# A change to a kernel

A Trainium2 kernel in raw Bass. Each change is traced through the code before it is run; then its result is given, and at the end why.

## The inputs

From the reference program:

~~~python
D_MODEL = 1024
BATCH = 1
SEQ = 256
DEPTH = 2
HEAD_DIM = 64
ROPE_THETA = 10000.0
Q_BLOCK = 128
MLA_HEADS = 4
MLA_NOPE = 64
MLA_ROPE = 32
MLA_V = 64
MLA_Q_LORA = 256
MLA_KV_LORA = 128
MOBA_HEADS = 6
MOBA_BLOCK = 256
MOBA_TOPK = 3
MOBA_Q_CHUNK = 32
DIL_HEADS = 6
DIL_PAIRS = ((128, 1), (512, 4), (2048, 16))
MLA_W = MLA_HEADS * MLA_V
MOBA_W = MOBA_HEADS * HEAD_DIM
DIL_W = DIL_HEADS * HEAD_DIM
MIX_W = MLA_W + MOBA_W + DIL_W
SPLITS = (MLA_Q_LORA, MLA_KV_LORA, MLA_ROPE, 3 * MOBA_W, 3 * DIL_W)
N_IN = sum(SPLITS)
N_EXPERTS = 64
N_GROUPS = 8
EXP_PER_GROUP = N_EXPERTS // N_GROUPS
TOP_K = 2
D_EXPERT = 256
MOE_BLOCK = 128
ALPHA = (2 * DEPTH) ** 0.25
BETA = (8 * DEPTH) ** -0.25
LN_EPS = 1e-5
RMS_EPS = 1e-6
kernel_name = "hymba_mla_moba_dilated_grouped_moe"
_drawn_inputs = setup_inputs
def setup_inputs(seed: int = 0) -> dict:
    key = jax.random.key(seed)
    ks = jax.random.split(key, 17)
    def nrm(k, shape, scale):
        return jax.random.normal(k, shape, jnp.float32) * scale
    x = nrm(ks[0], (BATCH, SEQ, D_MODEL), 1.0)
    col = jnp.concatenate([
        jnp.ones((MLA_Q_LORA + MLA_KV_LORA + MLA_ROPE + 2 * MOBA_W,), jnp.float32),
        jnp.full((MOBA_W,), BETA, jnp.float32),
        jnp.ones((2 * DIL_W,), jnp.float32),
        jnp.full((DIL_W,), BETA, jnp.float32)])
    w_in = nrm(ks[1], (DEPTH, D_MODEL, N_IN), D_MODEL ** -0.5) * col
    mla_q_norm = 1.0 + nrm(ks[2], (DEPTH, MLA_Q_LORA), 0.02)
    mla_w_uq = nrm(ks[3], (DEPTH, MLA_Q_LORA, MLA_HEADS * (MLA_NOPE + MLA_ROPE)), MLA_Q_LORA ** -0.5)
    mla_kv_norm = 1.0 + nrm(ks[4], (DEPTH, MLA_KV_LORA), 0.02)
    kv_col = jnp.tile(jnp.concatenate([jnp.ones((MLA_NOPE,), jnp.float32), jnp.full((MLA_V,), BETA, jnp.float32)]), MLA_HEADS)
    mla_w_ukv = nrm(ks[5], (DEPTH, MLA_KV_LORA, MLA_HEADS * (MLA_NOPE + MLA_V)), MLA_KV_LORA ** -0.5) * kv_col
    w_out = nrm(ks[6], (DEPTH, MIX_W, D_MODEL), MIX_W ** -0.5 * BETA)
    ln1_g = 1.0 + nrm(ks[7], (DEPTH, D_MODEL), 0.02)
    ln1_b = nrm(ks[8], (DEPTH, D_MODEL), 0.02)
    router_w = nrm(ks[9], (D_MODEL, N_EXPERTS), D_MODEL ** -0.5)
    router_b = nrm(ks[10], (N_EXPERTS,), 0.01)
    moe_w1 = nrm(ks[11], (DEPTH, N_EXPERTS, D_MODEL, D_EXPERT), D_MODEL ** -0.5)
    moe_w3 = nrm(ks[12], (DEPTH, N_EXPERTS, D_MODEL, D_EXPERT), D_MODEL ** -0.5)
    moe_w2 = nrm(ks[13], (DEPTH, N_EXPERTS, D_EXPERT, D_MODEL), D_EXPERT ** -0.5 * BETA)
    ln2_g = 1.0 + nrm(ks[14], (DEPTH, D_MODEL), 0.02)
    ln2_b = nrm(ks[15], (DEPTH, D_MODEL), 0.02)
    return {"x": x, "w_in": w_in, "mla_q_norm": mla_q_norm, "mla_w_uq": mla_w_uq,
            "mla_kv_norm": mla_kv_norm, "mla_w_ukv": mla_w_ukv, "w_out": w_out,
            "ln1_g": ln1_g, "ln1_b": ln1_b, "router_w": router_w, "router_b": router_b,
            "moe_w1": moe_w1, "moe_w3": moe_w3, "moe_w2": moe_w2,
            "ln2_g": ln2_g, "ln2_b": ln2_b}
def setup_inputs(seed=0):
    import zlib
    import numpy as np
    out = dict(_drawn_inputs(seed))
    spreads = {}
    factors = {'mla_q_norm': 8.0, 'mla_kv_norm': 8.0}
    for name, (base, spread) in spreads.items():
        noise = np.random.default_rng([zlib.crc32(name.encode()), seed]).standard_normal(out[name].shape)
        drawn = base * np.exp(spread * noise) if base else spread * noise
        out[name] = __import__('jax').numpy.asarray(drawn.astype(out[name].dtype))
    for name, factor in factors.items():
        out[name] = (out[name] * factor).astype(out[name].dtype)
    return out
~~~

## The kernel

This version passes the check below. Parts that the changes do not touch are left out, as marked.

~~~python
import numpy as np
DEPTH, SEQ, DM = 2, 256, 1024
P = 128
NT = SEQ // P
ROPE_THETA = 10000.0
MLA_HEADS, NOPE, ROPE, VDIM = 4, 64, 32, 64
Q_LORA, KV_LORA = 256, 128
HEADS, HD = 6, 64
GW = HEADS * HD
N_IN = Q_LORA + KV_LORA + ROPE + 6 * GW
QK = NOPE + ROPE
DC = DM // P
NE, NG, EPG, FE, TOP_K = 64, 8, 8, 256, 2
BLK = 32
NB = P // BLK
BATCHES = NE // NB
MAX_ROUNDS = SEQ // BLK
ALPHA = (2 * DEPTH) ** 0.25
LN_EPS, RMS_EPS = 1e-5, 1e-6
NEG = -1e30
BIG = 2.0 ** 127
SK = P + SEQ
C0 = Q_LORA + KV_LORA + ROPE
W13, W2 = 2 * DC * FE, 2 * DM
IN_COLS = [(0, C0)] + [(C0 + i * GW, GW) for i in range(6)]
# ... lines 26 to 31 stand in the diff
    r = np.arange(P)
    parts["ident"] = np.eye(P)
    parts["before"] = (r[:, None] < r[None, :])
    parts["ones"] = np.ones((P, P))
    parts["fold"] = (r[:, None] % BLK == np.arange(BLK)[None, :])
    parts["slot"] = np.broadcast_to(1 + np.arange(BLK), (P, BLK))
    for name, dim in (("64", HD), ("32", ROPE)):
        inv = np.float32(ROPE_THETA) ** (-np.arange(0, dim, 2, dtype=np.float32) / np.float32(dim))
        ang = np.arange(SEQ, dtype=np.float32)[:, None] * inv.astype(np.float32)[None, :]
        for fn, v in (("cos", np.cos(ang)), ("sin", np.sin(ang)), ("nsin", -np.sin(ang))):
            parts[fn + name] = v.reshape(NT, P, dim // 2).transpose(1, 0, 2).reshape(P, -1)
    q = np.broadcast_to(r[:, None] + P, (P, SEQ))
    k = np.broadcast_to(np.arange(SEQ), (P, SEQ))
# ... lines 45 to 48 left out
    parts["thresholds"] = np.broadcast_to(BLK * np.arange(1, MAX_ROUNDS), (P, MAX_ROUNDS - 1))
# ... lines 50 to 55 left out
def program(nc, a, consts, const_at, out):
# ... lines 57 to 66 left out
    w2 = a["moe_w2"].rearrange("l e (p c) d -> (l e) p (c d)", c=2)
# ... lines 68 to 70 left out
    with ctx:
# ... lines 72 to 80 left out
        w2_mem = sb("w2_odd", NB * W2)
# ... lines 82 to 87 left out
        w2_slots = [w2_views(w2_even), w2_views(w2_mem)]
# ... lines 89 to 142 left out
        scatter = part(NT * P)
        gate, pos = [part(NT * NE).rearrange("p (t e) -> p t e", t=NT) for i in range(2)]
        eg, hn = partial[:, 0, 0:FE], partial[:, 0, FE:2 * FE]
        hT = partial[:, 1, 0:2 * P].rearrange("p (c s) -> p c s", c=2)
        y_rows = moe_mem[:, 2 * 2 * FE:2 * 2 * FE + DM]
# ... lines 148 to 160 left out
        def const(name, lo=0, hi=None):
# ... lines 162 to 170 left out
        stats = small[:, 20:56].rearrange("p (t i s) -> p t i s", t=NT, i=3)
# ... lines 172 to 181 left out
        bank = [ctx.enter_context(nc.psum_tensor(f"bank{i}", [P, 512], F)) for i in range(8)]
# ... lines 183 to 186 left out
        Y = [[bank[4 + 2 * t + n] for n in range(2)] for t in range(NT)]
        class Signal:
            def __init__(self, name, per_layer=0, start=0):
                self.sem, self.per_layer = ctx.enter_context(nc.semaphore(name)), per_layer
                self.start = start
# ... lines 192 to 194 left out
        x_loaded = [Signal(f"x_loaded{t}") for t in range(NT)]
        stored = Signal("stored")
        half_in = Signal("block_0_first_half_in", 16)
        block_in = [Signal(f"block_{b}_in", (32 if b else 16)) for b in range(7)]
        w_out_in = [Signal(f"w_out_half{h}_in", 16) for h in range(2)]
        mla_w_in = Signal("mla_weights_in", 8 * 16)
        ln_in = [Signal(f"ln{turn + 1}_scales_in", 2 * 16) for turn in range(2)]
        w13_in = [[Signal(f"w13_{parity}_in{k}") for k in range(NB)] for parity in ("even", "odd")]
        w2_in = [[Signal(f"w2_{parity}_in{k}") for k in range(NB)] for parity in ("even", "odd")]
# ... lines 204 to 229 left out
        first_mid, first_mid_sb = Signal("first_batch_mid", 1), Signal("first_batch_mid_sb", 1)
        gathered = Signal("gathered_first_half"), Signal("gathered_second_half")
        part_psum, part_dve, part_act = Signal("part_psum", start=2 * NB), Signal("part_dve"), Signal("part_act")
        gu_psum, eg_ok, hn_ok = Signal("gu_psum"), Signal("eg_ok"), Signal("hn_ok")
        gated_ok, scT_psum, scT_sb = Signal("gated_ok"), Signal("scT_psum"), Signal("scT_sb")
        hT_psum, hT_sb = Signal("hT_psum"), Signal("hT_sb")
# ... lines 236 to 247 stand in the diff
        def plain(eng):
            eng.sem_inc(passed.sem, 1)
        def batches_before(eng, base):
            return eng.snap(base, min_val=0, max_val=DEPTH * BATCHES * MAX_ROUNDS)
        def start_batches(eng, base, l):
            after(eng, l, routed, 1)
            plain(eng)
            m = eng.value_load(iters[0:1, 0:1], min_val=BATCHES - 2, max_val=BATCHES * MAX_ROUNDS - 2)
            return m, batches_before(eng, base)
        ln_gb = ln1_gb, ln2_gb
        def load_ln(eng, l, turn):
            for j, v in enumerate("gb"):
                eng.dma_start(ln_gb[turn][:, j, :], a[f"ln{turn + 1}_{v}"][l].partition_broadcast(P)
                              ).then_inc(ln_in[turn].sem, 16)
        block = ctx.enter_context(nc.Block())
        @block.sync
        def _(sp):
# ... lines 265 to 267 left out
            for l in range(DEPTH):
# ... lines 269 to 275 left out
                def load_w13(e, k, parity):
                    for m, w in enumerate((w1, w3)):
                        sp.dma_start(w13_slots[parity][k][:, m, :, :].rearrange("p c f -> p (c f)"),
                                     w[l * NE + e * NB + k]).then_inc(w13_in[parity][k].sem, 16)
                def load_w2(e, k, parity):
                    sp.dma_start(w2_slots[parity][k].rearrange("p c d -> p (c d)"),
                                 w2[l * NE + e * NB + k]).then_inc(w2_in[parity][k].sem, 16)
                b0 = batches_before(sp, base)
                sp.wait_ge(part_psum.sem, b0 * NB + (part_psum.start - NB))
                load_block(0)
                if l == 0:
# ... lines 287 to 292 stand in the diff
                                 source.rearrange("p (h d) -> p h d", h=MLA_HEADS)[:, :, dims]).then_inc(mla_w_in.sem, 16)
                for c in range(2):
                    uq = a["mla_w_uq"][l, c * P:(c + 1) * P, :]
                    load_latent(uq_plain[:, c, :], uq, slice(0, NOPE))
                    load_latent(uq_turned[:, c, :], uq, slice(NOPE, QK))
# ... lines 298 to 320 left out
                load_ln(sp, l, 0)
# ... lines 322 to 328 left out
                load_w2(1, 2, 1)
# ... lines 330 to 332 left out
                for k in range(3):
                    load_w2(0, k, 0)
# ... lines 335 to 337 left out
                load_w2(0, 3, 0)
# ... lines 339 to 342 left out
                load_w2(1, 1, 1)
                after(sp, l, z_psum, 2)
                load_w2(1, 0, 1)
                m, b0 = start_batches(sp, base, l)
                def load_first(j, back, e, parity):
                    for k in range(NB):
                        sp.wait_ge(part_psum.sem, (b0 + j) * NB + (part_psum.start + k + 1 - back))
                        plain(sp)
                        load_w13(e, k, parity)
                def load_batch(j, back, e, parity):
                    load_first(j, back, e, parity)
                    sp.wait_ge(y2_psum.sem, (b0 + j) + (y2_psum.start + 1 - back // NB))
# ... lines 355 to 358 left out
                load_w2(1, 3, 1)
                sp.wait_ge(y2_psum.sem, b0 + (2 + y2_psum.start + 1 - 2))
                plain(sp)
                for k in range(NB):
                    load_w2(2, k, 0)
                load_batch(3, 2 * NB, 3, 1)
                for k in range(NB):
                    load_w2(3, k, 1)
                with sp.Fori(4, m, 2) as j_even:
                    for parity in range(2):
                        j = j_even + parity
                        load_batch(j, 2 * NB, j & (BATCHES - 1), parity)
                        for k in range(NB):
                            load_w2(j & (BATCHES - 1), k, parity)
                load_batch(m, 2 * NB, BATCHES - 2, 0)
# ... lines 374 to 389 stand in the diff
                cols = slice(h * 512, (h + 1) * 512)
                sp.dma_start(x_out[:, t, cols], x[:, t, cols]).then_inc(stored.sem, 16)
            sp.wait_ge(stored.sem, 4 * 16)
        @block.gpsimd
        def _(pool):
# ... lines 395 to 398 left out
            for l in range(DEPTH):
                def powers(i, lo, n):
                    after(pool, l, pow_in, i + 1)
                    nc.gpsimd.tensor_tensor(rstd[:, lo:lo + n], ms[:, lo:lo + n], const("minus_half", 0, n),
# ... lines 403 to 409 left out
                def plink(ins):
                    steps[0] += 1
                    ins.then_inc(pool_step.sem, 1)
                    after(pool, l, pool_step, steps[0])
                def by_column(v, h):
                    return r_cols[:, v, 4 * h:4 * h + 4].unsqueeze(2).broadcast_to([P, 4, NE])
                def total(first, out):
                    plink(first)
                    a0 = fold_mem[0]
                    plink(pt(a0[:, 0:2, :], a0[:, 0:2, :], a0[:, 2:4, :], ALU.add))
                    return pt(out, a0[:, 0, :], a0[:, 1, :], ALU.add)
                for h in range(2):
                    last = pt(fold_mem[h], router[:, 4 * h:4 * h + 4, :], by_column(1, h), ALU.mult)
                plink(last)
                plink(total(pt(fold_mem[0], fold_mem[0], fold_mem[1], ALU.add), fold_mem[1][:, 0, :]))
                for h in range(2):
                    last = pt(router[:, 4 * h:4 * h + 4, :], router[:, 4 * h:4 * h + 4, :], by_column(0, h), ALU.mult)
                plink(last)
                total(pt(fold_mem[0], router[:, 0:4, :], router[:, 4:8, :], ALU.add), fold_mem[0][:, 0, :]).then_inc(sums_ok.sem, 1)
# ... lines 429 to 438 left out
                for h in range(2):
                    cols = slice(h * 512, (h + 1) * 512)
                    pt(x[:, 1, cols], x[:, 1, cols], ln1_gb[:, 1, cols], ALU.add).then_inc(x1_ready.sem, 1)
# ... lines 442 to 447 left out
            pt(x[:, 0, quarter], x[:, 0, quarter], ln2_gb[:, 0, quarter], ALU.mult).then_inc(pool_step.sem, 1)
            pool.wait_ge(pool_step.sem, DEPTH * POOL_STEPS + 1)
            pt(x[:, 0, quarter], x[:, 0, quarter], ln2_gb[:, 1, quarter], ALU.add).then_inc(out_pool.sem, 1)
        @block.tensor
        def _(pe):
            for sig in (part_psum, y2_psum, y_added):
                pe.sem_inc(sig.sem, sig.start)
            base = pe.alloc_register("pe_batches")
            pe.reg_mov(base, 0)
            mm = nc.tensor.matmul
            def keep_warm(n, where=bank[3]):
                for i in range(n):
                    mm(where[:, 0:P], ident, ident, start=True, stop=True)
# ... lines 461 to 465 left out
            for l in range(DEPTH):
                def transpose_x(t):
                    for h in range(2):
# ... lines 469 to 473 left out
                        for c in range(4):
                            to = bank[2 * h + c // 2] if l and t == 0 else bank[2 * t + h]
# ... lines 476 to 770 left out
                mm(rank[:, 0:NE], const("before"), key[:, 0, :], start=True, stop=True,
                   skip_group_check=True)
# ... lines 773 to 785 left out
                def gather_first(t):
                    nc_ = nrm[t].rearrange("p (d c) -> p c d", c=DC)
                    for c in range(DC):
                        to, o = (bank[2], c * P) if c < 4 else (bank[3], (c - 4) * P) if c < 6 else (rank, (c - 4) * P)
# ... lines 790 to 798 left out
                mm(rank[:, NE:2 * NE], const("before"), key[:, 1, :], start=False, stop=True,
                   skip_group_check=True).then_inc(rank_psum.sem, 1)
                for t in range(NT):
                    last = mm(bank[0][:, 2 * NE:3 * NE], const("ones"), key[:, t, :], start=t == 0, stop=t == 1)
# ... lines 803 to 807 left out
                def gather(b):
# ... lines 809 to 811 left out
                    for c in range(DC):
                        for t in range(NT):
                            last = mm(bank[2 + c // 4][:, c % 4 * P:(c % 4 + 1) * P], xc[:, t, c, :],
# ... lines 815 to 817 left out
                def batch(j, parity, last_of_all):
                    b = b0 + (j + parity)
                    pe.wait_ge(xg_dve.sem, b + 1)
                    for k in range(NB):
                        if last_of_all and k == NB - 1:
                            keep_warm(6)
                        pe.wait_ge(w13_in[parity][k].sem, (b0 + j) * 16 + 32)
                        w = w13_slots[parity][k]
                        if k >= 2:
                            pe.wait_ge((part_dve if k % 2 == 0 else part_act).sem, b * 2 + 1)
                        for c in range(DC):
# ... lines 829 to 831 left out
                            last = mm(bank[k % 2][BLK * q:BLK * (q + 1), :], xg[:, c, BLK * k:BLK * (k + 1)],
                                      w[:, :, c, :], start=c < 4, stop=c >= 4)
                        last.then_inc(part_psum.sem, 1)
                    pe.wait_ge(part_dve.sem, b * 2 + 2)
                    pe.wait_ge(part_act.sem, b * 2 + 2)
                    for k in range(NB):
                        last = mm(bank[0][BLK * k:BLK * (k + 1), :], const("fold"), partial[:, k, :],
                                  start=True, stop=True)
                    last.then_inc(gu_psum.sem, 1)
                    pe.wait_ge(gated_ok.sem, b + 1)
                    for t in range(NT):
                        last = nc.tensor.transpose(bank[1][:, t * P:(t + 1) * P], gated[:, t, :], ident)
                    last.then_inc(scT_psum.sem, 1)
# ... lines 845 to 909 stand in the diff
                    batch(j, 1, False)
                batch(m, 0, False)
                batch(m, 1, True)
                if l < DEPTH - 1:
                    keep_warm(4)
                pe.reg_add(base, base, m + 2)
        @block.vector
        def _(v):
            base = v.alloc_register("dve_batches")
            v.reg_mov(base, 0)
            tt, ts, stt = nc.vector.tensor_tensor, nc.vector.tensor_scalar, nc.vector.scalar_tensor_tensor
# ... lines 921 to 923 left out
            def link(ins):
                steps[0] += 1
                ins.then_inc(dve_step.sem, 1)
                v.wait_ge(dve_step.sem, steps[0])
            for l in range(DEPTH):
                def signal(ins, sig, n):
                    ins.then_inc(sig.sem, 1)
                    after(v, l, sig, n)
                def copy_xT(t):
# ... lines 933 to 938 left out
                    for h, cols in ((0, (0, 1)), (1, (0, 1))) if t == 0 else ((0, (0, 1, 2, 3)),):
                        after(v, l, xT_psum, 2 * t + h + 1)
                        for c in cols:
                            last = ts(xT[:, 4 * h + c, t * P:(t + 1) * P], bank[2 * h if t == 0 else 2][:, c * P:(c + 1) * P],
                                      n2_cols[:, 0, 4 * h + c:4 * h + c + 1], n2_cols[:, 1, 4 * h + c:4 * h + c + 1],
                                      ALU.mult, ALU.add)
                        last.then_inc(xT_dve.sem, 1)
                def finish_rows(t):
                    after(v, l, xT_psum, 2 * t + 2)
                    after(v, l - 1, ln_in[1], 32)
                    for v_, op in ((0, ALU.mult), (1, ALU.add)):
# ... lines 950 to 985 left out
                def weight_sum(p, n):
                    b00, b10 = [w_blk[2 * p + 1][:, half, :] for half in (lower, upper)]
                    b01, b11 = [w_blk[2 * p + 2][:, half, :] for half in (lower, upper)]
                    if n == 1:
                        after(v, l, block_in[2 * p + 1], 32)
                        after(v, l, block_in[2 * p + 2], 32)
                        ins = tt(t_sum[p][0], b01, b00, ALU.subtract)
                    elif n == 2:
                        ins = tt(t_sum[p][1], b11, t_sum[p][0], ALU.subtract)
                    elif n == 3:
                        ins = tt(b01, b11, b01, ALU.subtract)
                    else:
                        after(v, l, prod, 7 * p + 2)
                        ins = tt(b10, b10, t_sum[p][1], ALU.subtract)
# ... lines 1000 to 1022 left out
                ts(ms[:, 2:4], sumsq[:, 2:4], 1.0 / KV_LORA, RMS_EPS, ALU.mult, ALU.add).then_inc(pow_in.sem, 1)
# ... lines 1024 to 1049 left out
                def mask(n):
                    scale = (QK if n < MLA_HEADS else HD) ** -0.5
# ... lines 1052 to 1055 left out
                    for t, (lo, hi) in enumerate(((0, P), (P, SK))):
                        last = nc.vector.tensor_tensor_reduce(
                            out=probs[n % PROBS][:, lo:hi], in0=score_bank[n if n < MLA_HEADS else n % 2][:, lo:hi],
                            in1=const(mask, P if t == 0 else 0, SEQ),
                            scale=-scale, scalar=3e38, op0=ALU.add, op1=ALU.min,
# ... lines 1061 to 1123 left out
                stt(out=router, in0=bank[7][:, 0:NE].unsqueeze(1).broadcast_to([P, DC, NE]), scalar=-1.0 / DM, in1=router,
                    op0=ALU.mult, op1=ALU.add).then_inc(router_ok.sem, 1)
                nc.vector.tensor_copy(logit_bias, bank[7][:, NE:2 * NE]).then_inc(logit_bias_ok.sem, 1)
# ... lines 1127 to 1136 left out
                def moments(t, o, eps, parts=2):
                    link(nc.vector.bn_aggr(mean_var[:, t, :], stats[:, t, 0:parts, :].rearrange("p i s -> p (i s)")))
                    ts(ms[:, o:o + 1], mean_var[:, t, 1:2], eps, None, ALU.add).then_inc(pow_in.sem, 1)
# ... lines 1140 to 1146 left out
                def stretch(turn, t, ready, halves=(0, 1)):
                    o = 4 + 2 * turn + t
                    after(v, l, pow_out, 2 + 2 * turn + t)
                    for h in halves:
                        cols = slice(h * 512, (h + 1) * 512)
                        stt(out=x[:, t, cols], in0=x[:, t, cols], scalar=rstd[:, o:o + 1], in1=ln_gb[turn][:, 1, cols],
                            op0=ALU.mult, op1=ALU.add).then_inc(ready.sem, 1)
# ... lines 1154 to 1201 left out
                def weigh(e, b):
# ... lines 1203 to 1207 left out
                    ts(here, here, -float(BLK), None, ALU.add).then_inc(gated_ok.sem, 1)
# ... lines 1209 to 1234 left out
                b0 = batches_before(v, base)
                place(1).then_inc(chosen_ok.sem, 1)
                v.wait_ge(chosen_ok.sem, b0 + 1)
                after(v, l, rank_psum, 3)
                link(nc.vector.tensor_reduce(red[:, 0:1], bank[0][:, 2 * NE:3 * NE], X, ALU.max))
                link(ts(v1[:, 0, 0:MAX_ROUNDS - 1], const("thresholds"), red[:, 0:1], None, ALU.is_lt))
                link(nc.vector.tensor_reduce(red[:, 1:2], v1[:, 0, 0:MAX_ROUNDS - 1], X, ALU.add))
                signal(ts(iters[:, :], red[:, 1:2], float(BATCHES), float(BATCHES - 2), ALU.mult, ALU.add), routed, 1)
# ... lines 1243 to 1245 left out
                v.wait_ge(gathered[0].sem, b0 + 1)
                for c in range(4):
                    last = ts(xg[:, c, :], bank[2][:, c * P:(c + 1) * P], g_cols[:, 0, c:c + 1], g_cols[:, 1, c:c + 1],
                              ALU.mult, ALU.add)
                last.then_inc(xg_dve.sem, 1)
                v.wait_ge(gathered[1].sem, b0 + 1)
                after(v, l, first_mid_sb, 1)
                for c in (6, 7):
                    last = ts(xg[:, c, :], bank[1][:, (c - 4) * P:(c - 3) * P], g_cols[:, 0, c:c + 1],
                              g_cols[:, 1, c:c + 1], ALU.mult, ALU.add)
                last.then_inc(xg_act.sem, 1)
                m, b0 = start_batches(v, base, l)
                def batch(j, last_of_all, e_next, first=False):
                    b = b0 + j
# ... lines 1260 to 1262 left out
                    if not last_of_all and not first:
                        choose_next()
                    for k in (0, 2):
                        if k == 2:
                            after(v, l, x1_ready, 2)
                        v.wait_ge(part_psum.sem, b * NB + (part_psum.start + k + 1))
                        nc.vector.tensor_copy(partial[:, k, :], bank[k % 2][:, :]).then_inc(part_dve.sem, 1)
                        if first and k == 0:
                            stretch(0, 0, x0_ready, (1,))
                            weights(1)
# ... lines 1273 to 1315 stand in the diff
                batch(0, False, 1, first=True)
                with v.Fori(1, m) as j:
                    batch(j, False, (j + 1) & (BATCHES - 1))
                batch(m, False, BATCHES - 1)
                batch(m + 1, True, None)
                v.reg_add(base, base, m + 2)
                b1 = batches_before(v, base)
                def deviation(t):
# ... lines 1324 to 1342 stand in the diff
                    center(1, 1, lambda h: Y[1][h][:, :])
                    stretch(1, 1, out_dve)
                    stretch(1, 0, out_dve, (0,))
        @block.scalar
        def _(act):
            base = act.alloc_register("act_batches")
            act.reg_mov(base, 0)
            fn = nc.scalar.activation
            act.dma_start(CT[:, 0:P], consts[:, 0:P]).then_inc(ident_in.sem, 16)
            act.wait_ge(small_set.sem, 1)
            def copy(dst, src):
                return fn(dst, src, ACT.Copy)
            copy(small[:, 8:16], small[:, 0:8])
            for l in range(DEPTH):
                def copy_xT(t, g, n):
                    after(act, l, xT_psum, n)
                    copy(xT[:, 4 * g:4 * g + 4, t * P:(t + 1) * P],
                         bank[2 * t + g][:, :].rearrange("p (c t) -> p c t", c=4)).then_inc(xT_act.sem, 1)
                def take_x(t):
                    if l == 0:
                        after(act, l, xT_psum, 2 * t + 2)
                        copy(xT[:, 4:8, t * P:(t + 1) * P], bank[2 * t + 1][:, :].rearrange("p (c t) -> p c t", c=4)
                             ).then_inc(xT_act.sem, 2 - t)
                        return
                    for h, cols in ((0, (2, 3)), (1, (2, 3))) if t == 0 else ((1, (0, 1, 2, 3)),):
                        after(act, l, xT_psum, 2 * t + h + 1)
                        for c in cols:
                            last = fn(xT[:, 4 * h + c, t * P:(t + 1) * P],
                                      bank[2 * h + 1 if t == 0 else 3][:, c * P:(c + 1) * P], ACT.Identity,
                                      scale=n2_cols[:, 0, 4 * h + c:4 * h + c + 1],
                                      bias=n2_cols[:, 1, 4 * h + c:4 * h + c + 1])
                        last.then_inc(xT_act.sem, 1)
                def normalise(l, t, halves=(0, 1)):
                    after(act, l, shift_ok, t + 1)
                    for h in halves:
                        fn(x[:, t, h * 512:(h + 1) * 512], Y[t][h][:, :], ACT.Identity,
                           scale=rstd[:, 6 + t:7 + t], bias=shift[:, t:t + 1]).then_inc(n2_ready.sem, 1)
                def take_roped(i, dst, t):
                    after(act, l, ropT_psum, i + 1)
                    copy(dst[:, :, t * P:(t + 1) * P],
                         turn_bank[i][:, 0:GW].rearrange("p (i t) -> p i t", i=3)).then_inc(ropT_sb.sem, 1)
                def copy_bank(p, n):
# ... lines 1385 to 1387 left out
                    copy(w_blk[2 * p + 1][:, n - 1, :], q_bank[p][:, 0:GW]).then_inc(copied.sem, 1)
# ... lines 1389 to 1395 left out
                def take_turned(i):
                    for z in range(2):
# ... lines 1398 to 1400 left out
                        copy(probsT[z], pT_bank[z][:, 0:SK]).then_inc(pT_sb.sem, 1)
                def take_output(i):
                    after(act, l, o_psum, i + 1)
                    copy(oT[:, i, :], o_bank[:, 0:SEQ]).then_inc(o_sb.sem, 1)
# ... lines 1405 to 1408 left out
                for t in range(NT):
                    after(act, l, h_psum, t + 1)
                    copy(c0[:, t, :], bank[t][:, 0:C0]).then_inc(h_act.sem, 1)
# ... lines 1412 to 1417 left out
                fn(ckvT, bank[5][:, 0:SEQ], ACT.Identity, scale=g_kv).then_inc(cT_sb.sem, 1)
# ... lines 1419 to 1421 left out
                copy(qaT[:, 0:2, :], bank[6][:, :].rearrange("p (i t) -> p i t", i=2)).then_inc(up_act.sem, 1)
                after(act, l, up_psum, 2)
                copy(qan[:, :, PLAIN:], bank[7][:, 0:2 * P].rearrange("p (t n) -> p t n", t=NT)).then_inc(up_act.sem, 1)
                take_roped(1, kT[0], 1)
                after(act, l, up_psum, 3)
                copy(kaT[:, 0:2, :], bank[6][:, :].rearrange("p (i t) -> p i t", i=2)).then_inc(up_act.sem, 1)
# ... lines 1428 to 1431 left out
                for i, dst in enumerate((qaT, kaT)):
# ... lines 1433 to 1436 left out
                    copy(dst[:, 2, :], bank[6 + i][:, 0:SEQ]).then_inc(upT_sb.sem, 1)
# ... lines 1438 to 1463 left out
                def route(t):
                    after(act, l, z_lin, t + 1)
                    fn(ez[:, t, :], ez[:, t, :], ACT.Exp, scale=-1.0).then_inc(z_exp.sem, 1)
                    fn(nrm[t], x[:, t, :], ACT.Identity, scale=rstd[:, 4 + t:5 + t], bias=shift[:, t:t + 1]
                       ).then_inc(n_ready.sem, 1)
                def seed(t, halves=(0, 1)):
                    for h in halves:
                        after(act, l, y_set, 2 * t + h + 1)
                        after(act, l, (x0_ready, x1_ready)[t], h + 1)
                        copy(Y[t][h][:, :], x[:, t, h * 512:(h + 1) * 512]).then_inc(y_seeded.sem, 1)
# ... lines 1474 to 1477 left out
                for q in (2, 3):
                    after(act, l, xT_psum, 6 + q)
                    copy(xT[:, 2 * q:2 * q + 2, P:2 * P],
                         (bank[3], bank[7])[q - 2][:, 0:256].rearrange("p (c t) -> p c t", c=2)).then_inc(xT_act.sem, 1)
                route(1)
                m, b0 = start_batches(act, base, l)
                seed(0, (0,))
                def copy_gathered(g):
                    act.wait_ge(gathered[1].sem, g + 1)
                    copy(xg[:, 4:8, :], bank[3][:, :].rearrange("p (c s) -> p c s", c=4)).then_inc(xg_act.sem, 1)
                after(act, l, cols_in, 96)
                after(act, l, first_mid, 1)
                for c in range(2):
                    last = fn(xg[:, 4 + c, :], bank[3][:, c * P:(c + 1) * P], ACT.Identity,
                              scale=g_cols[:, 0, 4 + c:5 + c], bias=g_cols[:, 1, 4 + c:5 + c])
                last.then_inc(first_mid_sb.sem, 1)
                def batch(j, last_of_all, first=False):
                    b = b0 + j
                    for k in (1, 3):
                        act.wait_ge(part_psum.sem, b * NB + (part_psum.start + k + 1))
                        copy(partial[:, k, :], bank[k % 2][:, :]).then_inc(part_act.sem, 1)
                        if first and k == 1:
                            seed(0, (1,))
# ... lines 1501 to 1516 stand in the diff
                batch(m, False)
                batch(m + 1, True)
                act.reg_add(base, base, m + 2)
                normalise(l, 0, (0, 1) if l < DEPTH - 1 else (1,))
def kernel(**inputs):
# ... lines 1522 to 1530 left out
    shape = (1, SEQ, DM)
# ... lines 1532 to 1535 left out
~~~

## The check

Each version is built for the chip and then run in the instruction-level simulator with its race detector on. The run must end, and the outputs must be finite and agree with the reference within bounds. A version can fail by a data race, a semaphore race, a deadlock, NaN or inf, wrong values, a read of memory that it has not written, or a refusal by the build. The simulator fills memory that was never written with NaN and refuses most reads of bytes that still belong to an earlier tile. The race detector takes semaphore waits and drains, with what follows from them, as order. Queue order serves between TensorE's matmuls and transposes, except in the row-tile case below; on another engine it does not order a compute instruction's write after an earlier compute instruction's read, whatever the distance. It also counts as data races, when nothing orders them, two engines on one PSUM bank and 32-partition quadrant, reads included; two matmuls from different row tiles of one tiling mode into one bank and quadrant; and two Pool instructions in which different Q7 cores both read or both write the same 16 partitions, the cores being counted from each operand's start partition. A wait on an engine's compute instruction covers its earlier compute instructions. Most reads of SBUF or PSUM bytes last written under another tensor's name are refused, padding included.

## Change 1, to the kernel above

~~~diff
--- before.py
+++ after.py
@@ -26,6 +26,7 @@
 PAIRS = (MLA_HEADS + 2 * HEADS) // 2
 PROBS = 6
 POOL_STEPS = 8
+LAST_COLS = ((0, 512), (512, 768), (768, 1024))
 DIL_PAIRS = ((128, 1), (512, 4), (2048, 16))
 def shape_constants():
     parts = {}
@@ -236,12 +237,11 @@
         y2_psum, y2_dve, y2_act, y_added = (
             Signal("y2_psum", start=2), Signal("y2_dve"), Signal("y2_act"), Signal("y_added", start=NT))
         pool_step = Signal("pool_step", POOL_STEPS)
-        w2_first_in = Signal("w2_last_first_half_in", 2 * 16)
+        w2_last_in = [[Signal(f"w2_last_part{i}_row{c}_in", 16) for c in range(2)] for i in range(3)]
         shift_ok, n2_ready = Signal("n2_shift_ok", 2), Signal("n2_ready", 4)
         out_dve, out_pool = Signal("out_dve"), Signal("out_pool")
-        half_step, hn_half = Signal("dve_half_step", 6), Signal("hn_last_first_half", 1)
-        hT_half, hT_half_sb = Signal("hT_last_first_half_psum", 1), Signal("hT_last_first_half_sb", 1)
-        y2_first, y_half = Signal("y2_last_first_half_psum", 1), Signal("y_first_half_added", 2)
+        y2_part, y_third_sb = Signal("y2_last_parts_psum", 2), Signal("y_last_third_part_sb", 1)
+        y_part = Signal("y_last_parts_added", 4)
         dve_step, dve_batch_step = Signal("dve_step"), Signal("dve_batch_step")
         def after(eng, l, sig, n):
             eng.wait_ge(sig.sem, l * sig.per_layer + (n + sig.start))
@@ -287,6 +287,9 @@
                     sp.dma_start(x[:, 1, :], x_in[:, 1, :]).then_inc(x_loaded[1].sem, 16)
                 load_block(1)
                 load_block(2)
+                if l:
+                    sp.wait_ge(part_psum.sem, b0 * NB + (part_psum.start - 1))
+                    load_ln(sp, l - 1, 1)
                 sp.wait_ge(y2_psum.sem, b0 + y2_psum.start)
                 def load_latent(to, source, dims):
                     sp.dma_start(to.rearrange("p (h d) -> p h d", h=MLA_HEADS),
@@ -374,16 +377,15 @@
                 for k in range(NB):
                     load_w2(BATCHES - 2, k, 0)
                 load_batch(m, NB, BATCHES - 1, 1)
-                for k in range(2):
-                    load_w2(BATCHES - 1, k, 1)
-                for h in range(2):
-                    for k in range(2, NB):
-                        e = l * NE + ((BATCHES - 1) * NB + k)
-                        sp.dma_start(w2_slots[1][k][:, :, h * 512:(h + 1) * 512],
-                                     w2[e].rearrange("p (c d) -> p c d", c=2)[:, :, h * 512:(h + 1) * 512]
-                                     ).then_inc((w2_in[1][k] if h else w2_first_in).sem, 16)
-                sp.wait_ge(part_psum.sem, (b0 + m) * NB + (part_psum.start + 2 * NB - 1))
-                load_ln(sp, l, 1)
+                last = l * NE + (BATCHES - 1) * NB
+                for sigs, (lo, hi) in zip(w2_last_in, LAST_COLS):
+                    for c in range(2):
+                        sp.dma_start(w2_mem[:, :].rearrange("p (k c d) -> p c k d", k=NB, c=2)[:, c, :, lo:hi],
+                                     w2[last:last + NB].rearrange("e p (c d) -> p c e d", c=2)[:, c, :, lo:hi]
+                                     ).then_inc(sigs[c].sem, 16)
+                if l == DEPTH - 1:
+                    sp.wait_ge(part_psum.sem, (b0 + m) * NB + (part_psum.start + 2 * NB - 1))
+                    load_ln(sp, l, 1)
                 sp.reg_add(base, base, m + 2)
             for t, h, sig, n in ((1, 0, out_dve, 1), (1, 1, out_dve, 2), (0, 1, out_pool, 1), (0, 0, out_dve, 3)):
                 sp.wait_ge(sig.sem, n)
@@ -845,65 +847,64 @@
                     if not last_of_all:
                         gather(b + 1)
                     else:
-                        keep_warm(12)
+                        keep_warm(8)
                     pe.wait_ge(scT_sb.sem, b + 1)
                     hc = hn.rearrange("p (f c) -> p c f", c=2)
                     def turn_hidden(c):
                         return nc.tensor.transpose(bank[1][:, SEQ + c * P:SEQ + (c + 1) * P], hc[:, c, :], ident)
-                    if last_of_all:
-                        after(pe, l, hn_half, 1)
-                        turn_hidden(0).then_inc(hT_half.sem, 1)
-                    else:
-                        pe.wait_ge(hn_ok.sem, b + 1)
-                        turn_hidden(0)
-                        turn_hidden(1).then_inc(hT_psum.sem, 1)
-                        pe.wait_ge(hT_sb.sem, b + 1)
+                    pe.wait_ge(hn_ok.sem, b + 1)
+                    turn_hidden(0)
+                    turn_hidden(1).then_inc(hT_psum.sem, 1)
+                    pe.wait_ge(hT_sb.sem, b + 1)
                     if not last_of_all:
                         pe.wait_ge(xg_dve.sem, b + 2)
                         pe.wait_ge(xg_act.sem, b + 2)
-                    def down(h, c):
+                    def down(c, lo, hi):
+                        h = lo // 512
                         for k in range(NB):
-                            last = mm(bank[2 + h][BLK * k:BLK * (k + 1), :], hT[:, c, BLK * k:BLK * (k + 1)],
-                                      w2_slots[parity][k][:, c, h * 512:(h + 1) * 512], start=c == 0, stop=c == 1)
+                            last = mm(bank[2 + h][BLK * k:BLK * (k + 1), lo - 512 * h:hi - 512 * h],
+                                      hT[:, c, BLK * k:BLK * (k + 1)], w2_slots[parity][k][:, c, lo:hi],
+                                      start=c == 0, stop=c == 1, skip_group_check=last_of_all)
                         return last
-                    def add_rows(t, h):
-                        return mm(Y[t][h][:, :], scatter[:, t * P:(t + 1) * P], y_rows[:, h * 512:(h + 1) * 512],
+                    def add_rows(t, lo, hi):
+                        h = lo // 512
+                        return mm(Y[t][h][:, lo - 512 * h:hi - 512 * h], scatter[:, t * P:(t + 1) * P], y_rows[:, lo:hi],
                                   start=False, stop=True, skip_group_check=True)
                     if last_of_all:
-                        for k in range(2):
-                            pe.wait_ge(w2_in[parity][k].sem, (b0 + j) * 8 + 16)
-                        after(pe, l, w2_first_in, 2 * 16)
-                        after(pe, l, hT_half_sb, 1)
-                        down(0, 0)
-                        pe.wait_ge(hn_ok.sem, b + 1)
-                        turn_hidden(1).then_inc(hT_psum.sem, 1)
-                        pe.wait_ge(hT_sb.sem, b + 1)
-                        down(0, 1).then_inc(y2_first.sem, 1)
-                        for k in range(NB):
-                            pe.wait_ge(w2_in[parity][k].sem, (b0 + j) * 8 + 16)
-                            for c in range(2):
-                                last = mm(bank[3][BLK * k:BLK * (k + 1), :], hT[:, c, BLK * k:BLK * (k + 1)],
-                                          w2_slots[parity][k][:, c, 512:1024], start=c == 0, stop=c == 1)
-                        last.then_inc(y2_psum.sem, 1)
+                        first, third, fourth = LAST_COLS
+                        after(pe, l, w2_last_in[0][0], 16)
+                        down(0, *first)
+                        after(pe, l, w2_last_in[0][1], 16)
+                        down(1, *first).then_inc(y2_part.sem, 1)
+                        after(pe, l, w2_last_in[1][0], 16)
+                        down(0, *third)
+                        after(pe, l, w2_last_in[1][1], 16)
+                        down(1, *third).then_inc(y2_part.sem, 1)
+                        pe.wait_ge(y2_dve.sem, b + 1)
+                        for t in range(NT):
+                            add_rows(t, *first).then_inc(y_part.sem, 1)
+                        after(pe, l, w2_last_in[2][0], 16)
+                        down(0, *fourth)
+                        after(pe, l, w2_last_in[2][1], 16)
+                        down(1, *fourth).then_inc(y2_psum.sem, 1)
+                        after(pe, l, y_third_sb, 1)
+                        for t in range(NT):
+                            add_rows(t, *third).then_inc(y_part.sem, 1)
+                        pe.wait_ge(y2_act.sem, b + 1)
+                        for t in range(NT):
+                            add_rows(t, *fourth).then_inc(y_added.sem, 1)
                     else:
                         for k in range(NB):
-                            pe.wait_ge(w2_in[parity][k].sem, (b0 + j) * 8 + 16)
-                        down(0, 0)
-                        down(0, 1)
-                        down(1, 0)
-                        down(1, 1).then_inc(y2_psum.sem, 1)
-                    pe.wait_ge(y2_dve.sem, b + 1)
-                    if last_of_all:
-                        add_rows(0, 0).then_inc(y_half.sem, 1)
-                        pe.wait_ge(y2_act.sem, b + 1)
-                        add_rows(0, 1).then_inc(y_added.sem, 1)
-                        add_rows(1, 0).then_inc(y_half.sem, 1)
-                        add_rows(1, 1).then_inc(y_added.sem, 1)
-                    else:
+                            pe.wait_ge(w2_in[parity][k].sem, (b0 + j) * 8 + (16 - 16 * l * parity))
+                        for h in range(2):
+                            down(0, 512 * h, 512 * h + 512)
+                            last = down(1, 512 * h, 512 * h + 512)
+                        last.then_inc(y2_psum.sem, 1)
+                        pe.wait_ge(y2_dve.sem, b + 1)
                         pe.wait_ge(y2_act.sem, b + 1)
                         for t in range(NT):
-                            add_rows(t, 0)
-                            add_rows(t, 1).then_inc(y_added.sem, 1)
+                            add_rows(t, 0, 512)
+                            add_rows(t, 512, 1024).then_inc(y_added.sem, 1)
                 m, b0 = start_batches(pe, base, l)
                 with pe.Fori(0, m, 2) as j:
                     batch(j, 0, False)
@@ -1273,43 +1274,20 @@
                             weigh(0, b)
                             choose_next()
                     v.wait_ge(eg_ok.sem, b + 1)
-                    own = [0]
-                    def blink(ins):
-                        own[0] += 1
-                        ins.then_inc(dve_batch_step.sem, 1)
-                        v.wait_ge(dve_batch_step.sem, b * 3 + own[0])
-                    def by_half(ap, c):
-                        return ap.rearrange("p (f c) -> p c f", c=2)[:, c, :]
-                    def activate(e, gate_in, up, out, step):
-                        step(ts(e, e, 1.0, None, ALU.add))
-                        step(nc.vector.reciprocal(e, e))
-                        step(tt(e, e, gate_in, ALU.mult))
-                        return tt(out, e, up, ALU.mult)
                     gate_in, up = bank[0][:, 0:FE], bank[0][:, FE:2 * FE]
-                    if last_of_all:
-                        def hlink(ins):
-                            own[0] += 1
-                            ins.then_inc(half_step.sem, 1)
-                            after(v, l, half_step, own[0])
-                        for c, sig in ((0, hn_half), (1, hn_ok)):
-                            activate(by_half(eg, c), by_half(gate_in, c), by_half(up, c), by_half(hn, c), hlink
-                                     ).then_inc(sig.sem, 1)
-                        v.sem_inc(dve_batch_step.sem, 3)
-                    else:
-                        activate(eg, gate_in, up, hn, blink).then_inc(hn_ok.sem, 1)
+                    stt(out=eg, in0=eg, scalar=1.0, in1=gate_in, op0=ALU.add, op1=ALU.mult).then_inc(dve_batch_step.sem, 1)
+                    v.wait_ge(dve_batch_step.sem, b + 1)
+                    stt(out=hn, in0=eg, scalar=0.5, in1=up, op0=ALU.mult, op1=ALU.mult).then_inc(hn_ok.sem, 1)
                     if not last_of_all:
                         copy_gathered(b + 1)
                     v.wait_ge(hT_psum.sem, b + 1)
                     turned_h = bank[1][:, SEQ:2 * SEQ].rearrange("p (c s) -> p c s", c=2)
-                    if last_of_all:
-                        nc.vector.tensor_copy(hT[:, 1, :], turned_h[:, 1, :]).then_inc(hT_sb.sem, 1)
-                    else:
-                        nc.vector.tensor_copy(hT, turned_h).then_inc(hT_sb.sem, 1)
+                    nc.vector.tensor_copy(hT, turned_h).then_inc(hT_sb.sem, 1)
                     if not last_of_all:
                         v.wait_ge(scT_psum.sem, b + 1)
                         weigh(e_next, b + 1)
                     if last_of_all:
-                        after(v, l, y2_first, 1)
+                        after(v, l, y2_part, 1)
                     else:
                         v.wait_ge(y2_psum.sem, b + (y2_psum.start + 1))
                     nc.vector.tensor_copy(y_rows[:, 0:512], bank[2][:, :]).then_inc(y2_dve.sem, 1)
@@ -1324,19 +1302,23 @@
                     after(v, l, pow_out, 4 + t)
                     ts(shift[:, t:t + 1], mean_var[:, t, 0:1], rstd[:, 6 + t:7 + t], -1.0, ALU.mult, ALU.mult
                        ).then_inc(shift_ok.sem, 1)
-                after(v, l, y_half, 1)
-                nc.vector.bn_stats(stats[:, 0, 0, :], Y[0][0][:, :])
+                def sums(t, i):
+                    lo, hi = LAST_COLS[i]
+                    h = lo // 512
+                    return nc.vector.bn_stats(stats[:, t, i, :], Y[t][h][:, lo - 512 * h:hi - 512 * h])
+                for i in range(2):
+                    for t in range(NT):
+                        after(v, l, y_part, 2 * i + t + 1)
+                        sums(t, i)
                 v.wait_ge(y_added.sem, b1 * NT + 1)
-                link(nc.vector.bn_stats(stats[:, 0, 1, :], Y[0][1][:, :]))
-                moments(0, 6, LN_EPS / ALPHA ** 2)
+                link(sums(0, 2))
+                moments(0, 6, LN_EPS / ALPHA ** 2, 3)
+                v.wait_ge(y_added.sem, b1 * NT + 2)
+                link(sums(1, 2))
+                deviation(0)
+                moments(1, 7, LN_EPS / ALPHA ** 2, 3)
                 if l == DEPTH - 1:
                     center(1, 0, lambda h: Y[0][h][:, :], (0,))
-                after(v, l, y_half, 2)
-                nc.vector.bn_stats(stats[:, 1, 0, :], Y[1][0][:, :])
-                deviation(0)
-                v.wait_ge(y_added.sem, b1 * NT + 2)
-                link(nc.vector.bn_stats(stats[:, 1, 1, :], Y[1][1][:, :]))
-                moments(1, 7, LN_EPS / ALPHA ** 2)
                 if l < DEPTH - 1:
                     deviation(1)
                 else:
@@ -1501,16 +1483,19 @@
                             seed(1)
                             after(act, l, y_seeded, 4)
                     act.wait_ge(gu_psum.sem, b + 1)
-                    fn(eg, bank[0][:, 0:FE], ACT.Exp, scale=-1.0).then_inc(eg_ok.sem, 1)
+                    fn(eg, bank[0][:, 0:FE], ACT.Tanh, scale=0.5).then_inc(eg_ok.sem, 1)
                     act.wait_ge(scT_psum.sem, b + 1)
                     copy(scatter, bank[1][:, 0:SEQ]).then_inc(scT_sb.sem, 1)
                     if not last_of_all:
                         copy_gathered(b + 1)
-                    else:
-                        after(act, l, hT_half, 1)
-                        copy(hT[:, 0, :], bank[1][:, SEQ:SEQ + P]).then_inc(hT_half_sb.sem, 1)
+                    lo = 512
+                    if last_of_all:
+                        lo, hi = LAST_COLS[1]
+                        after(act, l, y2_part, 2)
+                        copy(y_rows[:, lo:hi], bank[3][:, lo - 512:hi - 512]).then_inc(y_third_sb.sem, 1)
+                        lo = hi
                     act.wait_ge(y2_psum.sem, b + (y2_psum.start + 1))
-                    copy(y_rows[:, 512:1024], bank[3][:, :]).then_inc(y2_act.sem, 1)
+                    copy(y_rows[:, lo:], bank[3][:, lo - 512:]).then_inc(y2_act.sem, 1)
                 batch(0, False, first=True)
                 with act.Fori(1, m) as j:
                     batch(j, False)
~~~

### Trace

1. Hunks in order.
- `LAST_COLS`: column ranges 0:512, 512:768, 768:1024.
- Signals: six `w2_last_in` (16 per layer), `y2_part` (2), `y_third_sb` (1), `y_part` (4) replace the half signals.
- SP: `load_ln(sp, l - 1, 1)` moves to the start of layer 1.
- SP: the last batch's w2 arrives in six DMAs into `w2_mem`.
- PE: the last batch's `down` and `add_rows` run in three column parts on banks 2, 3 and `Y` (banks 4 to 7); the `w2_in` wait changes.
- DVE: the gate becomes two `stt`; `dve_batch_step` counts 1 per batch.
- DVE: `bn_stats` in three parts, `moments(..., 3)`.
- ACT: `Tanh` replaces `Exp`; bank 3 is copied out in two pieces.

2. New DMAs. Both sides are `[128, 4, n]` fp32, partition dim first, last dim contiguous with n = 512 or 256. Index `k*W2 + c*1024 + d` matches `w2_slots[1][k][:, c, d]`, given four views of `w2_mem` (lines left out). Is the slot free? `load_batch(m, NB, ...)` waits `y2_psum >= b0 + m + 2`. With start 2, that means batch m-1, the last odd reader, has finished. Each DMA has its own semaphore at 16 per layer. This closes.

3. `w2_in` counts. Take m = 14 per layer, so 16 batches. Layer 0's odd slots get loads for batches 1, 3, ..., 13: seven, 112. Batch 15 no longer increments them. In layer 1, b0 = 16; for j = 0, parity 1 the wait is 128 + 16 - 16 = 128 = 112 + 16. For j = 12 it is 28*8 = 224 = 14*16. Even slots: eight loads give 128, and the first wait in layer 1 is 144. The counts agree.

4. `load_ln` move. In layer 1 SP waits `part_psum >= 64 + 7`, below the 72 that layer 0 reaches, so it passes. `finish_rows` waits `after(v, l - 1, ln_in[1], 32)` = 32. SP issues the load after `load_block(2)`, whose body is left out; no printed SP wait before it depends on `finish_rows`. The second load waits `part_psum >= (b0 + m)*4 + 15`, which follows DVE's layer-1 work through `xg_dve`, so the overwrite of `ln2_gb` follows its readers. Whether `ln2_gb` aliases other memory is left out.

5. Gate. silu(g) = g * 0.5 * (1 + tanh(g/2)). The first `stt` gives (eg + 1) * g, the second eg * 0.5 * up. Each has one PSUM input. `dve_batch_step >= b + 1` orders the pair, and every batch increments once. ACT's read of bank 0 precedes through `eg_ok`. The Trainium skill, "ScalarE: Activation LUTs", puts tanh in exp's set with a 4 ULP budget. Correct.

6. Hidden transposes in the last batch. PE waits `scT_sb >= b + 1` before writing bank 1, so ACT's `scatter` copy is done. DVE reads bank 1 after `hT_psum`, and PE waits `hT_sb`. The removed waits `hn_half`, `hT_half`, `hT_half_sb` are replaced by the ordinary ones, each incremented once per batch.

7. Written-bits in bank 3. `down(0, *third)` starts columns 0:256 per quadrant, `down(1, *third)` adds. `down(0, *fourth)` clears the bits and writes 256:512; data in 0:256 stays and nothing adds to it later. Values hold.

8. Bank 3 between PE and ACT in the last batch. PE: `down(1, *third).then_inc(y2_part.sem, 1)` brings `y2_part` to 2. ACT: `after(act, l, y2_part, 2)`, then `copy(y_rows[:, lo:hi], bank[3][:, lo - 512:hi - 512])`, reading bank 3, columns 0:256, all four quadrants, and incrementing `y_third_sb`. PE goes on: `pe.wait_ge(y2_dve.sem, b + 1)`, `add_rows(t, *first)`, `after(pe, l, w2_last_in[2][0], 16)`, `down(0, *fourth)`. With lo = 768, h = 1, that writes bank 3, columns 256:512, quadrant k for k = 0..3.
Is the write ordered after ACT's read? `y2_dve` comes from DVE's copy of bank 2, which waited `y2_part >= 1`, `hT_psum` and `eg_ok`; all ACT work behind those precedes the third copy. `w2_last_in` is DMA completion issued by SP earlier. `after(pe, l, y_third_sb, 1)` stands after `down(1, *fourth)`. Is the read ordered after the write? ACT waits only for `y2_part >= 2`, raised before the fourth part. The two accesses are unordered. The Trainium skill, "PSUM — Partial Sum Buffer", states that two engines on one bank and quadrant collide even at disjoint columns, and the check counts this as a data race. It arises at batch 15 of layer 0.

9. Bank 2. DVE reads after `y2_part >= 1`; the third and fourth parts write bank 3 only. ACT's final copy of 256:512 waits `y2_psum`, raised by `down(1, *fourth)`. Both are ordered.

10. `Y` banks between PE and DVE. `add_rows(t, *first)` writes banks 4, 6 and raises `y_part` to 1, 2; `sums(t, 0)` reads those after the waits, and PE does not write them again. `add_rows(t, *third)` writes banks 5, 7, columns 0:256, `y_part` 3, 4. DVE's `sums(0, 1)` reads bank 5 after `y_part >= 3`. PE then waits `y2_act >= b + 1` and `add_rows(0, *fourth)` writes bank 5, columns 256:512. `y2_act` comes from ACT, which does not wait on DVE's `bn_stats`, and `sums(t, 1)` carries no increment. A second unordered pair on one bank, and the same on bank 7. It comes after step 8's pair.

11. Statistics. `stats` has `i=3`, 2*3*6 = 36 columns, matching `small[:, 20:56]`. Parts hold 512, 256 and 256 elements. How `bn_aggr` weighs unequal counts, the Trainium skill does not say; at worst this gives wrong values, met later than the race. `y_added >= b1*2 + 1` with start 2 and b1 = 16: before the last batch the count is 2 + 30 = 32, so 33 and 34 are the two fourth adds. `deviation(0)` reads `mean_var[:, 0]` after `pow_out`, which follows `moments(0, ...)`.

12. Build. Ten... the signal count grows by six plus three and loses seven, a net of two semaphores; no memory is added. `skip_group_check` is an argument of `mm` already and covers the new partial-bank groups. No refusal follows from the printed lines.

13. Weighing. Counts and arithmetic hold. No semaphore chain joins ACT's copy of bank 3 columns 0:256 and PE's `down(0, *fourth)` into columns 256:512, on any schedule, since the wait on `y_third_sb` comes after those matmuls. Banks 5 and 7 repeat the fault with DVE. The forecast is a data race by PSUM bank conflict in layer 0's last batch, ahead of any value error.

Verdict before the run: it fails with a data race (chance of passing: 7 in 100).

### Result

The version failed with a data race.

~~~text
PsumBankConflict: PSUM bank conflict (core 0): PE WRITE(bank3) and the earlier Activation READ(bank3) both use PSUM bank 3, partitions 0-31, and nothing orders them: the earlier instruction is Activation instruction #198 and engine PE is only synchronized with Activation instructions through #197.
Prior Instruction I-4906 : ACT Activation wait:S[y2_last_parts_psum]>=2 out=[dt.float32@moe_set+1536:[[4096, 128], [1, 256]]] in=[dt.float32@bank3_set:[[512, 128], [1, 256]], 0, 1, 0] func=ActivationFunctionType.Copy  update:S[y_last_third_part_sb]++1
Current Instruction I-1969 :  PE Matmult wait:S[w2_last_part2_row0_in]>=16 out=[dt.float32@bank3_set+256:[[512, 32], [1, 256]]] in=[dt.float32@w2_odd_set+768:[[8192, 128], [1, 256]], dt.float32@moe_set+512:[[4096, 128], [1, 32]]] start_tensor_calc=True stop_tensor_calc=False tile_size=(128, 32) tile_position=(0, 0) 
~~~

## Trying a fix

Step 8 found this fault: the message's I-4906 is ACT's read of `bank3` columns 0:256, and I-1969 is `down(0, *fourth)`, whose wait on `y_third_sb` stands too late. Step 10's unordered pair on banks 5 and 7 needs its own signal from `sums(t, 1)`.

~~~diff
--- before.py
+++ after.py
@@ -243,4 +243,5 @@
         y2_part, y_third_sb = Signal("y2_last_parts_psum", 2), Signal("y_last_third_part_sb", 1)
         y_part = Signal("y_last_parts_added", 4)
+        y_third_read = Signal("y_last_third_part_read", NT)
         dve_step, dve_batch_step = Signal("dve_step"), Signal("dve_batch_step")
         def after(eng, l, sig, n):
@@ -884,13 +885,14 @@
                         for t in range(NT):
                             add_rows(t, *first).then_inc(y_part.sem, 1)
+                        after(pe, l, y_third_sb, 1)
                         after(pe, l, w2_last_in[2][0], 16)
                         down(0, *fourth)
                         after(pe, l, w2_last_in[2][1], 16)
                         down(1, *fourth).then_inc(y2_psum.sem, 1)
-                        after(pe, l, y_third_sb, 1)
                         for t in range(NT):
                             add_rows(t, *third).then_inc(y_part.sem, 1)
                         pe.wait_ge(y2_act.sem, b + 1)
                         for t in range(NT):
+                            after(pe, l, y_third_read, t + 1)
                             add_rows(t, *fourth).then_inc(y_added.sem, 1)
                     else:
@@ -1310,5 +1312,7 @@
                     for t in range(NT):
                         after(v, l, y_part, 2 * i + t + 1)
-                        sums(t, i)
+                        ins = sums(t, i)
+                        if i == 1:
+                            ins.then_inc(y_third_read.sem, 1)
                 v.wait_ge(y_added.sem, b1 * NT + 1)
                 link(sums(0, 2))
~~~

PE now starts the fourth part only after ACT's copy, which needs just `y2_part` at 2, already raised. The fourth adds wait for `sums(t, 1)`, which needs `y_part` at 3 and 4, raised earlier, so neither wait closes a cycle. `y_third_read` rises by 2 per layer and costs one semaphore. The remaining risk is a fault hidden until now: the moved `load_ln` with its left-out neighbours, or `bn_aggr` over unequal parts. A pass is likely. Chance of passing: 80 in 100.

The patched version passed the check.

The run confirms both new orders: the fourth matmuls wait for ACT's copy, and each fourth add waits for its `sums(t, 1)`; the patched version was not run on a chip. This cures the fault and keeps the three parts. It gives up the overlap of ACT's copy with the fourth matmuls, and of each `sums(t, 1)` with the fourth add into the same bank. A bank that is free by then, such as bank 0, could take the fourth `down` part instead; with `sums(t, 1)` kept where it is, the pairs on banks 5 and 7 would still need an order such as `y_third_read`. The `y_third_read` edits were not tested alone.

## Why change 1 failed

The rule is in the message and in the Trainium skill, "PSUM — Partial Sum Buffer": two engines on one bank and quadrant collide even at disjoint columns. Before the change, ACT copied the `down` results out of bank 3 only after `y2_psum`, when all its matmuls were done.

A chip would be harmed whenever the two accesses overlap in time: that page reports status 1004 and, mostly, wrong data for the reader (not run).

The trace in hindsight. The forecast was right. Step 8 decided it and named the pair that the message reports. "Batch 15 of layer 0" and the counts in steps 3, 4 and 11 rest on the assumed m = 14; the message does not print the batch number, but its waits are those of the last batch of layer 0, so only the number 15 stays assumed in that phrase. Steps 2 and 4 rested on left-out lines (the `w2_mem` views, `load_block`, aliasing of `ln2_gb`); the patched version keeps that code, which settles them for the simulator. Step 12 claims that `skip_group_check` covers the new partial-bank groups; the patched version keeps those groups and passed. Step 10's race was not run alone; the patched version orders that pair too. Step 11's doubt about unequal `bn_aggr` parts is settled for the simulator: the patched version keeps parts of 512, 256 and 256 elements, and its outputs agree within the bounds.

To carry over. When a PSUM result is split into column parts so that evacuation starts early, map each part to its bank and check that semaphores order every later matmul into that bank and quadrant, directly or through a chain, after the earlier part's reader, even at disjoint columns. The same holds for any other two engines that access one bank and quadrant: one access must be ordered before the other.
